# A change to a kernel

A Trainium2 kernel in Tile. Each change is traced through the code before it is run; then its result is given, and at the end why.

## The inputs

From the reference program:

~~~python
D_MODEL = 1024
BATCH = 1
SEQ = 256
DEPTH = 2
CHUNK = 64
Q_BLOCK = 128
EPS = 1e-6
MAX_OFFSET = 4096
HG_HEADS = 4
HG_DK = 128
HG_DV = 128
HG_WIDTH = HG_HEADS * HG_DV
MLA_HEADS = 8
MLA_NOPE = 64
MLA_ROPE = 32
MLA_V = 64
MLA_Q_LORA = 384
MLA_KV_LORA = 256
MLA_DQK = MLA_NOPE + MLA_ROPE
MLA_WIDTH = MLA_HEADS * MLA_V
ROPE_BASE = 10000.0
N_EXPERTS = 16
N_GROUPS = 4
EXPERTS_PER_GROUP = N_EXPERTS // N_GROUPS
TOPK_GROUPS = 1
TOP_K = 2
D_EXPERT = 512
IN_SIZES = (HG_HEADS * HG_DK,
            HG_HEADS * HG_DK,
            HG_HEADS * HG_DV,
            HG_WIDTH,
            MLA_Q_LORA,
            MLA_KV_LORA,
            MLA_ROPE,
            2 * D_MODEL)
IN_COLS = int(sum(IN_SIZES))
IN_SPLITS = tuple(int(v) for v in np.cumsum(IN_SIZES)[:-1])
GRID_W = 64
CTX_LEN = 256
N_MIXERS = 4
BLOCK = 128
WINDOW = 128
WIN_HEADS = 16
WIN_KV = 4
WIN_HD = 64
AX_HEADS = 8
AX_KV = 2
AX_HD = 128
ML_HEADS = 4
ML_DK = 128
ML_DV = 256
ML_CHUNK = 128
D_FF = 2816
def setup_inputs(seed=0):
    out = dict(first_inputs(seed))
    for name, value in second_inputs(seed + 1).items():
        if name != "x":
            out[name + "_2"] = value
    return out
def setup_inputs(seed=0):
    import zlib
    import numpy as np
    out = dict(_drawn_inputs(seed))
    spreads = {}
    factors = {'norm1_g': 3.889,
     'hg_lb_logits': 3.277,
     'hg_norm_g': 3.274,
     'q_norm_g': 3.676,
     'kv_norm_g': 5.863,
     'win_q_norm_2': 8.0,
     'win_k_norm_2': 8.0,
     'win_sink_2': 8.0}
    for name, (base, spread) in spreads.items():
        noise = np.random.default_rng([zlib.crc32(name.encode()), seed]).standard_normal(out[name].shape)
        drawn = base * np.exp(spread * noise) if base else spread * noise
        out[name] = jnp.asarray(drawn.astype(out[name].dtype))
    for name, factor in factors.items():
        out[name] = (out[name] * factor).astype(out[name].dtype)
    return out
~~~

## The kernel

This version passes the check below. Parts that the changes do not touch are left out, as marked.

~~~python
from contextlib import ExitStack, contextmanager, nullcontext
import numpy as np
import concourse.bass as bass
import concourse.tile as tile
from concourse import mybir
from concourse._compat import with_exitstack
F32 = mybir.dt.float32
F32R = mybir.dt.float32r
BF = mybir.dt.bfloat16
I32 = mybir.dt.int32
AF = mybir.ActivationFunctionType
OP = mybir.AluOpType
AX = mybir.AxisListType
PSUM = bass.MemoryType.PSUM
D = 1024
T = 256
KD = D // 128
EPS = 1e-6
NE = 16
SL = 64
# ... lines 21 to 43 left out
        at = sum(x.shape[1] for x in parts)
# ... lines 45 to 87 left out
def tile_kernel(ctx, tc, A, out, dbg=None, stop=None):
    nc = tc.nc
    uid = [0]
    def nm(p="t"):
        uid[0] += 1
        return f"{p}_{uid[0]}"
    def pool(name, bufs=1, space=None, es=ctx, side=None):
# ... lines 95 to 99 left out
        return es.enter_context(tc.tile_pool(reuse_waits="tile", **kw))
    def dump(name, ap):
        if dbg and name in dbg:
            nc.sync.dma_start(dbg[name], ap)
    const = pool("const")
    ring = pool("ring", bufs=6)
    def ctile(shape, dt=F32, name=None):
        n = name or nm("c")
        return const.tile(shape, dt, name=n, tag=n)
    V, S, G, PE = nc.vector, nc.scalar, nc.gpsimd, nc.tensor
# ... lines 110 to 125 left out
    def load_w(src, r0, kc, c0, n, q=None):
        w = wtile(kc, n)
        (q or nc.sync).dma_start(w, src[r0:r0 + kc * 128, c0:c0 + n].rearrange("(k p) n -> p k n", p=128))
        return w
# ... lines 130 to 146 left out
    def stage_rows(i, st, queue):
        at = 0
        for name, r in _ROWS[i]:
# ... lines 150 to 157 left out
            queue.dma_start(st[at:at + r], src)
            at += r
    tp_es = ExitStack()
    tp = pool("trig", 1, es=tp_es)
    first = [tp.tile([128, 128], F32, name=f"stage{i}") for i in range(2)]
    for i in range(2):
        stage_rows(i, first[i], nc.scalar)
    posi = tp.tile([128, T], I32, name="posi")
# ... lines 166 to 178 stand in the diff
    ident = C("ident")
    ones = ctile([128, 128], name="ones")
    V.memset(ones, 1.0)
    epsc = ctile([128, 1], name="epsc")
    V.memset(epsc, EPS)
    onec = ctile([128, 1], name="onec")
    V.memset(onec, 1.0)
    xT = ctile([128, KD, T], name="xT")
    cols = ctile([128, ncol], name="cols")
    cact = ctile([128, 24], name="cact")
# ... lines 189 to 195 left out
        S.activation(dst, x, AF.Exp, scale=-1.0)
        S.activation(dst, dst, AF.Ln, bias=1.0)
        S.activation(dst, dst, AF.Exp, scale=-1.0)
    flip = [0]
    def evac(dst, src):
        flip[0] ^= 1
        if flip[0]:
            V.tensor_copy(dst, src)
        else:
            S.copy(dst, src)
# ... lines 206 to 214 left out
        ps = pp.tile([128, 512], F32, name=nm("ps"), tag="ps")
# ... lines 216 to 224 left out
    for b, at, v in ((0, SLOTS - 1, 0), (1, SLOTS - 1, 1), (1, SLOTS + 15, 2)):
# ... lines 226 to 228 left out
            ps = par.tile([128, 512], F32, name=nm("ps"), tag="ps")
# ... lines 230 to 243 left out
        V.tensor_scalar(n_, n_, 12582912.0, None, op0=OP.add)
        V.tensor_scalar(n_, n_, 12582912.0, None, op0=OP.subtract)
# ... lines 246 to 271 left out
    lg = colr("hg_lb_logits", 0, 8).rearrange("p (l h) -> p l h", l=2)
# ... lines 273 to 292 left out
        bias = colr("ada_b" if blk == 0 else "ada_b_2", 48 * l, 48)
        m = mods[key]
        w = [[load_w(w_src, 512 * s, 4, 512 * js[i], 512) for s in range(2)] for i in range(n)]
        ps = P.tile([128, 512], F32, name=nm("ps"), tag="ad")
# ... lines 297 to 303 left out
        p2 = P.tile([128, 4, 128], F32, name=nm("ps"), tag="ad")
# ... lines 305 to 312 left out
        done.update((key, j) for j in js)
    def mod(key, part, k, v=0):
        assert (key, 2 * part + k // 4) in done
        return mods[key].t[:, v, 8 * part + k:8 * part + k + 1]
    def gain(key, part, gname, goff, name, v=0, t=None, half=None):
        hs = range(2) if half is None else (half,)
        assert {(key, 2 * part + h) for h in hs} <= done
        if t is None:
            t = ctile([128, KD], name=name)
        ks = slice(4 * hs[0], 4 * hs[-1] + 4)
        V.scalar_tensor_tensor(t[:, ks], mods[key].t[:, v, 8 * part:8 * part + 8][:, ks], 1.0, colr(gname, goff, KD)[:, ks], op0=OP.add,
                               op1=OP.mult)
        return t
    def rstd_of(sumps, n, dst):
        S.activation(dst, sumps, AF.Ln, scale=1.0 / n, bias=epsc[:dst.shape[0]])
        S.activation(dst, dst, AF.Exp, scale=-0.5)
# ... lines 329 to 333 left out
    rnorm = ctile([128, T], name="rnorm")
    class Stats:
        def __init__(self, pp, sq, at_once=False):
            self.ps = pp.tile([128, 512], F32, name=nm("ps"), tag="ps")
            self.sq, self.n, self.first = sq, 0, 0 if at_once else KD - 3
        def add(self, k):
            n = self.n
            self.n += 1
            sq = self.sq() if n else rnorm
            after_square(S.activation(sq, xT[:, k], AF.Square))
            if 0 < n <= self.first:
                V.tensor_tensor(rnorm, rnorm, sq, OP.add)
            if n >= self.first:
                PE.matmul(self.ps[:, :T], ones, rnorm if n == self.first else sq, start=(n == self.first), stop=(n == KD - 1))
            if n == KD - 1:
                rstd_of(self.ps[:, :T], D, rnorm)
    def norm_stats(x, pp, sp, also):
        ps = pp.tile([128, 512], F32, name=nm("ps"), tag="ps")
# ... lines 352 to 359 left out
    def split_act(hi, lo, src, lo_eng=None):
        S.copy(hi, src)
        (lo_eng or V).tensor_tensor(lo, src, hi.bitcast(F32), OP.subtract)
    def norm_split(x, gn, sh, pp, sp, w, hh=None, hl=None, before=None, late=None, r=None):
# ... lines 364 to 391 left out
            ps = pp.tile([128, 2, T], F32, name=nm("ps"), tag="ps")
# ... lines 393 to 421 left out
            t = hlp.tile([128, 1024], F32R, name=nm(p), tag="hl")[:, :n]
# ... lines 423 to 427 left out
    def split_to(hi, lo, raw, lo_eng=None):
        S.copy(hi, raw)
        (lo_eng or V).tensor_tensor(lo, raw, hi.bitcast(F32), OP.subtract)
    def split_w(raw, hlp, kc, widths=(128, 128), engs=(V, G)):
        r, at = [], 0
        for i, n in enumerate(widths):
            hi, lo = pair(hlp, (kc, n))
            split_to(hi, lo, raw[:, :, at:at + n], engs[i])
            r.append((hi, lo))
            at += n
        return r
# ... lines 439 to 442 left out
        PE.matmul(ps, wh, ah, start=start, stop=False, skip_group_check=True)
        PE.matmul(ps, wh, al, start=False, stop=False, skip_group_check=True)
        latest[0] = PE.matmul(ps, wl, ah, start=False, stop=stop, skip_group_check=True).ins
    def dense2(pp, ws, a, kc, k0=0, tag="mm"):
        ps = pp.tile([128, 2, T], F32, name=nm("mm"), tag=tag)
        for k in range(kc):
            for b, (wh, wl) in enumerate(ws):
                n = wh.shape[2]
                mm3(ps[:n, b], wh[:, k0 + k], wl[:, k0 + k], a[0](k), a[1](k), k == 0 and b == 0, k == kc - 1)
        return ps
    def dense_tok(pp, ws, hh, hl):
        ps = pp.tile([128, 2, 256], F32, name=nm("mm"), tag="mm")
        for k in range(KD):
            wh, wl = ws[k // 4]
            for t in range(2):
                ts = slice(128 * t, 128 * t + 128)
                mm3(ps[:, t], hh[:, k, ts], hl[:, k, ts], wh[:, k % 4], wl[:, k % 4], k == 0 and t == 0, k == KD - 1)
        return ps
    def weave(steps, fillers):
        fillers = list(fillers)
        for _ in steps:
# ... lines 464 to 467 left out
    def token_mix(l):
        key = (0, l)
        with ExitStack() as es:
# ... lines 471 to 479 left out
                def tile(self, shape, dt, name=None, tag=None, bufs=None, bufs_=bufs):
                    tag = {"sq": "t1", "rs": "t1", "adas": "ad", "s2": "t2", "p": "t2", "pT": "t2", "adar": "sm"}.get(tag, tag)
                    return (sq_ if tag in mixing else sp_).tile(shape, dt, name=name, tag=tag, bufs=bufs_[tag])
# ... lines 483 to 487 left out
                def tile(self, shape, dt, name=None, tag=None):
                    return pp.tile(shape, dt, name=name, tag=tag, bufs={"ps": 1, "ad": 1, "mm": 3, "lv": 2, "o": 1}[tag])
# ... lines 490 to 500 left out
            hh = hp.tile([128, KD, T], F32R, name="hh")
            hl = hp.tile([128, KD, T], F32R, name="hl")
# ... lines 503 to 595 left out
                ps = P.tile([128, 2, 2, 128], F32, name=nm("ps"), tag="ps")
# ... lines 597 to 641 left out
                        at = sp.tile([128, 128], F32, name=nm("at"), tag="at")
# ... lines 643 to 653 left out
                pn = P.tile([128, 2, T], F32, name=nm("ps"), tag="ps")
# ... lines 655 to 694 left out
                pq = P.tile([128, 2, T], F32, name=nm("ps"), tag="ps")
# ... lines 696 to 711 left out
            def queries(s):
                hi, lo = pair(hlp, (3, 2, 128))
                for d0, s0, n in ((0, 0, 96), (96, 80, 16), (112, 64, 16)):
                    split_to(hi[:, :, :, d0:d0 + n], lo[:, :, :, d0:d0 + n], M.rqs[s // 2][:, :, 2 * (s % 2):2 * (s % 2) + 2, s0:s0 + n])
                ps = dense2(P, [(hi[:, :, e], lo[:, :, e]) for e in range(2)], ca, 3)
                M.qx[s] = H()
                V.tensor_tensor(M.qx[s], ps, bc2(M.tb), OP.mult)
            def keys_values():
# ... lines 720 to 733 left out
                pr = P.tile([128, 2, 128], F32, name=nm("ps"), tag="ps")
# ... lines 735 to 742 left out
                for t in range(2):
                    ts = slice(128 * t, 128 * t + 128)
# ... lines 745 to 751 left out
            scale = float(96 ** -0.5)
            tiles = ((0, slice(0, 128)), (1, slice(128, 384)))
            def attend():
                for hb in range(4):
# ... lines 756 to 758 left out
                    for e in range(2):
# ... lines 760 to 768 left out
                        for t, sl in tiles:
                            S.activation(p_[:, sl], ps[:, sl], AF.Exp, scale=scale, bias=sm[:, 2 + t:3 + t],
                                         accum_out=sm[:, 4 + t:5 + t])
# ... lines 772 to 776 left out
                    for e in range(2):
                        hd = 2 * hb + e
                        pt = P.tile([128, 512], F32, name=nm("ps"), tag="ps")
# ... lines 780 to 785 left out
                        PE.matmul(o[:, 128:256], M.vt[1][:, 64 * hd:64 * hd + 64], pT[:, 256:384], start=False, stop=True,
                                  skip_group_check=True)
# ... lines 788 to 791 left out
            def branch_gate(n, j):
                ps = proj(2720 + 1024 * j, n, (V, G))
                x_ = sig[n, j] = H()
# ... lines 795 to 822 left out
            experts = Experts(l)
            oa, ob = [(lambda k, x=x: x[0][k // 2][:, k % 2], lambda k, x=x: x[1][k // 2][:, k % 2]) for x in ((oa_h, oa_l), (ob_h, ob_l))]
            mg_h, mg_l = [], []
            for n in range(4):
# ... lines 827 to 832 left out
                wab = split_w(rab, hlp, 8)
                pa = dense2(P, wab, oa, 4)
                V.tensor_tensor(sig[n, 0], sig[n, 0], pa, OP.mult)
                pb = dense2(P, wab, ob, 4, k0=4)
                V.tensor_tensor(sig[n, 1], sig[n, 1], pb, OP.mult)
                V.tensor_tensor(sig[n, 0], sig[n, 0], sig[n, 1], OP.add)
                ada(f"m{n}")
                experts.early()
                mg_h.append(H(dt=F32R))
                mg_l.append(H(dt=F32R))
# ... lines 843 to 854 stand in the diff
        def __init__(self, l):
            self.l, self.es, self.n = l, ExitStack(), 0
            self.order = [(0, 0, i) for i in range(4)]
            for e in range(1, NE):
                self.order += [(e, 0, i) for i in range(4)] + [(e - 1, 1, i) for i in range(2)]
            self.order += [(NE - 1, 1, i) for i in range(2)]
# ... lines 861 to 890 left out
    def moe(l, experts):
        key = (0, l)
        with ExitStack() as es:
            es.enter_context(experts.es)
            wts = experts.wts
            experts.turns(es)
            mp = pool("moe", 1, es=es)
            sp = pool("moes", 2, es=es)
            pp = pool("moep", 1, PSUM, es)
            def ps_(tag="gu", shape=(128, 512)):
                return pp.tile(list(shape), F32, name=nm("ps"), tag=tag, bufs={"gu": 2, "t": 1, "y": 1, "yT": 1}[tag])
            class PP:
# ... lines 903 to 924 stand in the diff
            be = sp.tile([128, 4, SL], F32, name=nm("be"), tag="heo", bufs=1).rearrange("p a b -> p (a b)")[:, 0:128].rearrange("p (n i j) -> p n i j", i=4, j=4)
            bg = mp.tile([128, 2, 4, 4], F32, name="bg")
            ws = mp.tile([128, 6, 8], F32, name="ws")
            pw6 = mp.tile([128, 8, 6], F32, name="pw6")
            mx = mp.tile([128, 2, 2], F32, name="mx")
            b4 = bi.rearrange("p t (g e) -> p (t g) e", e=4)
            g4 = ws[:, 4].rearrange("p (t g) -> p t g", t=2)
            def ahead(m, v):
                n = m.shape[1]
                V.tensor_tensor(m, v[:, :, :, None].to_broadcast([128, n, 4, 4]), v[:, :, None, :].to_broadcast([128, n, 4, 4]), OP.is_ge)
# ... lines 935 to 957 left out
            V.tensor_tensor(cmb, cmb, mx[:, 1][:, :, None].to_broadcast([128, 2, NE]), OP.mult)
            dump(f"cmb{l}", cmb)
            pc = ps_("t")
            PE.matmul(pc[:, 0:16], trib, mkb[:, 0], start=True, stop=True, skip_group_check=True)
            PE.matmul(pc[:, 16:32], onesb, mkb[:, 0], start=False, stop=False, skip_group_check=True)
            PE.matmul(pc[:, 16:32], trib, mkb[:, 1], start=False, stop=True, skip_group_check=True)
            PE.matmul(pc[:, 32:48], onesb, mkb[:, 0], start=False, stop=False, skip_group_check=True)
            PE.matmul(pc[:, 32:48], onesb, mkb[:, 1], start=False, stop=True, skip_group_check=True)
            cnt = mp.tile([1, NE], I32, name="cnt")
            V.tensor_copy(cnt, pc[0:1, 32:48])
# ... lines 968 to 981 stand in the diff
                    for k in range(k0, k0 + 2):
                        for t in range(2):
# ... lines 984 to 1005 stand in the diff
                PE.matmul(yT[:, 2 * i:2 * i + 2].rearrange("p a (b c) -> p (a b) c", c=128), zero, zero[:, None, :].to_broadcast([64, 4, 128]),
                          start=True, stop=False, skip_group_check=True)
            def gate_up(ps, xg, off, wg, wu, ks=range(KD)):
                for k in ks:
                    PE.matmul(ps[0:64], xg[:, k, off:off + SL], wg[k // 4][:, k % 4], start=(k == 0), stop=(k == KD - 1), skip_group_check=True)
                    m = PE.matmul(ps[64:128], xg[:, k, off:off + SL], wu[k // 4][:, k % 4], start=(k == 0), stop=(k == KD - 1), skip_group_check=True)
                return m
            def gate_up_few(ps, xg, off, wg, wu, ks=range(KD)):
                for k in ks:
                    for i, w in enumerate((wg, wu)):
# ... lines 1016 to 1020 left out
            def swiglu(ps, tag):
                n = ps.shape[1]
                x_ = sp.tile([128, 512], F32, name=nm("gx"), tag=tag, bufs=1)[64:128, 0:n]
# ... lines 1024 to 1026 left out
            def turn(x_, he):
                pt = ps_("t")
                for j in range(4):
                    PE.transpose(pt[:, SL * j:SL * j + SL], x_[:, 128 * j:128 * j + 128], ident[64:128, 64:128])
                V.tensor_copy(he, pt[:, :4 * SL].rearrange("p (j s) -> p j s", j=4))
            def turn_few(x_, he, pad=False):
                if pad:
                    V.memset(he[:, :, SL // 2:], 0.0)
                pt = ps_("t")
                for j in range(2):
                    PE.transpose(pt[:, SL * j:SL * j + SL], x_[:, 128 * j:128 * j + 128], ident[64:128, 64:128])
                V.tensor_copy(he[:, :, 0:SL // 2].rearrange("p (c j) s -> p j c s", c=2),
                              pt[:, :2 * SL].rearrange("p (j c s) -> p j c s", j=2, c=2))
# ... lines 1040 to 1055 stand in the diff
                    for g in range(4):
                        m = PE.matmul(py[32 * g:32 * g + 32, 0:256], he[:, j, 0:SL // 2], cut(e, j, g // 2)[:, 256 * (g % 2):256 * (g % 2) + 256],
                                      start=(j == 0), stop=(j == 3), skip_group_check=True)
                    if j == 1:
                        yield m.ins
                S.activation(y[0][:, 0:256], py[:, 0:256], AF.Copy, scale=w)
                V.scalar_tensor_tensor(y[1][:, 0:256], py[:, 0:256], w, y[0][:, 0:256].bitcast(F32), op0=OP.mult, op1=OP.subtract)
                for a in (0, 64):
                    b, r = slice(a + 32, a + 64), slice(a, a + 32)
                    S.activation(y[0][r, 256:512], py[b, 0:256], AF.Copy, scale=w[r])
                    V.scalar_tensor_tensor(y[1][r, 256:512], py[b, 0:256], w[r], y[0][r, 256:512].bitcast(F32), op0=OP.mult, op1=OP.subtract)
                yield m.ins
            def run(steps):
                for _ in steps:
                    pass
# ... lines 1071 to 1076 left out
            def beyond(e, w, level):
                at = SL if level == 1 else SL * level - SL // 2
                last = at + SL >= T
                if not last:
                    tc.mark_branch_hint_location(f"over{l}_{e}_{level}", "LikelyTaken", [mybir.EngineType.PE])
                po = sp.tile([128, 2], F32, name=nm("po"), tag="po", bufs=1)
                pg = sp.tile([128, 2, 2 * SL], F32R, name=nm("pg"), tag="pgo", bufs=1)
                for t in range(2):
                    V.tensor_scalar(po[:, t:t + 1], pos[:, t, e:e + 1], float(-at), None, op0=OP.add)
                    for h in range(2):
# ... lines 1087 to 1093 stand in the diff
                                      stop=(t == 1 and i == 1), skip_group_check=True)
                    (S.copy if h else V.tensor_copy)(xr[64 * h:64 * h + 64], ps[64 * h:64 * h + 64])
                yield
                ps = ps_("t")
# ... lines 1098 to 1107 stand in the diff
                yield
                ps = ps_("gu")
                m = (gate_up_few if level == 1 else gate_up)(ps, xo, 0, w[0], w[1])
                x_ = swiglu(ps[:, 0:256 if level == 1 else 512], "gxo")
# ... lines 1112 to 1130 stand in the diff
                    scatter(y_, tabs[i][0])
# ... lines 1132 to 1137 stand in the diff
                for t in range(2):
                    V.tensor_tensor(lists[g][:, t].rearrange("p (e s) -> p e s", s=SL), slots[:, None, :].to_broadcast([128, 4, SL]),
                                    pos[:, t, 4 * g:4 * g + 4, None].to_broadcast([128, 4, SL]), OP.is_equal)
            def features(g, ks):
                if g not in xgs:
                    xgs[g] = mp.tile([128, KD, 4 * SL], F32, name=nm("xg"), tag="b8", bufs=2)
                gather(xgs[g], lambda t: lists[g][:, t], ks)
# ... lines 1145 to 1147 left out
            for e in range(NE):
                g, j = divmod(e, 4)
                if j == 0:
                    _, counts = nc.values_load_multi_w_load_instructions(cnt[0:1, e:e + 4], min_val=0, max_val=T)
                if e == 4 and l:
                    experts.spare()
                experts.ahead(6 * e + 14 - experts.n)
                if l and e == NE - 1:
                    for f in win_loads:
                        rings.remove(ring)
                        rings.insert(0, ring)
                        win_raw.append(f())
                tc.mark_branch_hint_location(f"over{l}_{e}", "LikelyTaken", [mybir.EngineType.PE])
                w = (wts[e, 0][0::2], wts[e, 0][1::2])
# ... lines 1162 to 1185 stand in the diff
                def sq():
                    nsq[0] ^= 1
                    return sp.tile([128, 512], F32, name=nm("sq"), tag="gxo" if nsq[0] else "gx", bufs=1)[:, 0:T]
                st = Stats(P, sq, True)
# ... lines 1190 to 1196 stand in the diff
                    rs = sp.tile([128, 2], F32, name=nm("rs"), tag="wc" if t else "po", bufs=1)
                    S.activation(x2, win_raw[t], AF.Square, accum_out=rs[:, 0:1])
                    rstd_of(rs[:, 0:1], D, rs[:, 1:2])
                    V.tensor_scalar(win_raw[t], win_raw[t], rs[:, 1:2], None, op0=OP.mult)
            for h in range(2):
                fs = slice(256 * h, 256 * h + 256)
# ... lines 1203 to 1209 stand in the diff
                for i in range(2):
                    for k in range(2):
                        for q in range(2):
                            r = slice(64 * q, 64 * q + 64)
                            m = PE.matmul(yT[:, 4 * h + 2 * q + k], y_[i][r, fs][:, 128 * k:128 * k + 128], pt[r], start=False, stop=False,
                                          skip_group_check=True)
                for k in range(4 * h, 4 * h + 4):
                    V.scalar_tensor_tensor(xT[:, k], yT[:, k], mod(key, 5, k), xT[:, k], op0=OP.mult, op1=OP.add)
# ... lines 1218 to 1228 left out
    def win_attention(l, key):
        with ExitStack() as es:
            hp = pool("wh", 1, es=es)
            hlp = pool("whl", 12, es=es)
            wp = pool("wbig", 1, es=es)
# ... lines 1234 to 1243 left out
                def tile(self, shape, dt, name=None, tag=None):
                    tag = {"ad": "ps"}.get(tag, tag)
                    return pp.tile(shape, dt, name=name, tag=tag, bufs={"ps": 3, "mm": 4, "o": 1}[tag])
            P = PP()
            hh = hp.tile([128, KD, T], F32R, name="hh2")
            hl = hp.tile([128, KD, T], F32R, name="hl2")
            ch = hp.tile([128, KD, T], F32R, name="ch2")
            cl = hp.tile([128, KD, T], F32R, name="cl2")
            kh, kl = [wp.tile([128, 4, 2, T], F32R, name=n) for n in ("kh", "kl")]
# ... lines 1253 to 1262 left out
                ps = P.tile([128, 2, T], F32, name=nm("ps"), tag="ps")
# ... lines 1264 to 1273 left out
            h, hc = act(hh, hl), act(ch, cl)
            w_qkv = A["win_w_qkv_2"][0]
            raw = win_raw[3]
            wk = split_w(win_raw[2], hlp, 8)
            wv = [pair(hlp, (4, 256)) for _ in range(2)]
# ... lines 1279 to 1282 left out
            p2 = P.tile([128, 2, T], F32, name=nm("ps"), tag="ps")
# ... lines 1284 to 1300 left out
            gn = gain(key, 1, "norm_mix_2", 8 * l, f"gm_{l}")
# ... lines 1302 to 1306 left out
            dump("x_first", xT)
            cosw, sinw = C("cosw"), C("sinw")
            def bc2(x):
                return x[:, None, :].to_broadcast([128, 2, T])
            vt = wp.tile([128, 4, T], F32, name="vtw")
            def flat(x):
                return x.rearrange("p a b -> p (a b)")
            def head_norm(ps, gcol, turn):
                x = sp.tile([128, 2, T], F32, name=nm("xk"), tag="xk")
# ... lines 1316 to 1321 stand in the diff
                pn = P.tile([128, 2, T], F32, name=nm("ps"), tag="ps")
                PE.matmul(flat(pn), C("bd64"), flat(s_), start=True, stop=True)
                if turn:
                    b_ = sp.tile([128, 2, T], F32, name=nm("rb"), tag="sq")
                    V.tensor_tensor(b_, p2, bc2(sinw), OP.mult)
                    G.tensor_tensor(x, x, bc2(cosw), OP.mult)
# ... lines 1328 to 1355 stand in the diff
            for u in range(16):
                ada_fill(f"win.{u}", P, sp)
                hb, t = u // 2, u % 2
                kv = hb // 2
                ts = slice(128 * t, 128 * t + 128)
# ... lines 1361 to 1369 stand in the diff
                V.scalar_tensor_tensor(sm[:, 2:4], sm[:, 0:2], -scale, nsink[:, 2 * hb:2 * hb + 2], op0=OP.mult, op1=OP.min)
                p_ = [sp.tile([128, 512], F32, name=nm("pw"), tag="pw", bufs=4) for _ in range(2)]
                for e in range(2):
                    S.activation(p_[e], sc[e], AF.Exp, scale=scale, bias=sm[:, 2 + e:3 + e], accum_out=sm[:, 4 + e:5 + e])
                V.tensor_tensor(sm[:, 6:8], sm[:, 2:4], sink[:, 2 * hb:2 * hb + 2], OP.add)
# ... lines 1375 to 1378 left out
                for e in range(2):
# ... lines 1380 to 1383 left out
                    pt = P.tile([128, 4, 128], F32, name=nm("ps"), tag="ps")
# ... lines 1385 to 1392 left out
                for j in range(4):
                    for e in range(2):
                        PE.matmul(po[64 * e:64 * e + 64, 0:128], vt[:, j, 64 * kv:64 * kv + 64], pT[e][:, j], start=(j == 0), stop=(j == 3),
                                  skip_group_check=True)
# ... lines 1397 to 1400 left out
    def residual_dense(w_src, a, key, P, hlp, sq):
        a = act(*a)
        st = Stats(P, sq)
# ... lines 1404 to 1411 left out
        S.activation(dst, y, AF.Copy, scale=w(1))
        V.scalar_tensor_tensor(dst[:, 1:T], y[:, 0:T - 1], w(0), dst[:, 1:T], op0=OP.mult, op1=OP.add)
        V.scalar_tensor_tensor(dst[:, 0:T - 1], y[:, 1:T], w(2), dst[:, 0:T - 1], op0=OP.mult, op1=OP.add)
    def short_conv(l, key):
        with ExitStack() as es:
            hp = pool("sh", 1, es=es)
            hlp = pool("shl", 8, es=es)
# ... lines 1419 to 1421 left out
                def tile(self, shape, dt, name=None, tag=None):
                    tag = {"ad": "ps"}.get(tag, tag)
                    return pp.tile(shape, dt, name=name, tag=tag, bufs={"ps": 2, "mm": 6}[tag])
            P = PP()
            hh = hp.tile([128, KD, T], F32R, name="hh3")
            hl = hp.tile([128, KD, T], F32R, name="hl3")
            zh = hp.tile([128, KD, T], F32R, name="zh")
            zl = hp.tile([128, KD, T], F32R, name="zl")
            gn = gain(key, 1, "norm_mix_2", 8 * l, f"gm_{l}")
# ... lines 1431 to 1448 left out
    def conv_ffn(l, key):
        with ExitStack() as es:
            widen(es, 2)
            hp = pool("fh", 1, es=es)
            hlp = pool("fhl", 16, es=es)
# ... lines 1454 to 1456 left out
                def tile(self, shape, dt, name=None, tag=None):
                    tag = {"ad": "ps"}.get(tag, tag)
                    return pp.tile(shape, dt, name=name, tag=tag, bufs={"ps": 1, "mm": 3, "yT": 1}[tag])
            P = PP()
            hh = hp.tile([128, KD, T], F32R, name="hh4")
            hl = hp.tile([128, KD, T], F32R, name="hl4")
            gn = gain(key, 4, "norm_ffn_2", 8 * l, f"gf_{l}")
# ... lines 1464 to 1467 left out
            yT = pp.tile([128, KD, T], F32, name=nm("yT"), tag="yT")
            first = [True] * 4
            nb = FF // 128
            def down(g, zh, zl, wd):
                for k in range(2):
                    wdh, wdl = wd[k]
                    last = g + k == nb - 1
                    for n in range(KD):
                        ns = slice(128 * n, 128 * n + 128)
                        mm3(yT[:, n], wdh[:, ns], wdl[:, ns], zh[:, k], zl[:, k], first[n // 2], last)
                        first[n // 2] = False
# ... lines 1479 to 1516 left out
    done = set()
# ... lines 1518 to 1534 left out
                    ps = pp.tile([128, 512], F32, name=nm("ps"), tag="ps")
# ... lines 1536 to 1544 left out
        experts = token_mix(l)
# ... lines 1546 to 1549 left out
        key = (1, l)
# ... lines 1551 to 1576 left out
~~~

## The check

Each version is built for the chip and then run in the instruction-level simulator with its race detector on. The run must end, and the outputs must be finite and agree with the reference within bounds. A version can fail by a data race, a semaphore race, a deadlock, NaN or inf, wrong values, a read of memory that it has not written, or a refusal by the build. The simulator fills memory that was never written with NaN and refuses most reads of bytes that still belong to an earlier tile. Tile gives a tile its slot at its first write; tiles of one tag take their slots in the order in which the code first writes them, while other ready work may be reordered; a deadlock over slots is found when the kernel is built. The race detector takes semaphore waits and drains, with what follows from them, as order. Queue order serves between TensorE's matmuls and transposes, except in the row-tile case below; on another engine it does not order a compute instruction's write after an earlier compute instruction's read, whatever the distance. It also counts as data races, when nothing orders them, two engines on one PSUM bank and 32-partition quadrant, reads included; two matmuls from different row tiles of one tiling mode into one bank and quadrant; and two Pool instructions in which different Q7 cores both read or both write the same 16 partitions, the cores being counted from each operand's start partition. A wait on an engine's compute instruction covers its earlier compute instructions. Most reads of SBUF or PSUM bytes last written under another tensor's name are refused, padding included.

## Change 1, to the kernel above

~~~diff
--- before.py
+++ after.py
@@ -166,13 +166,15 @@
     nc.scalar.dma_start(posi, A["positions"][0:1, :].to_broadcast([128, T]))
     rbias = ctile([128, NE], name="rbias")
     sink = ctile([128, 16], name="sink")
-    wrt = ctile([128, KD, 2 * NE], name="wrt")
+    wrt = ctile([128, KD, NE], name="wrt")
+    wrg = ctile([128, KD, NE], name="wrg")
+    logit0 = ctile([128, NE], name="logit0")
+    lgs = ctile([128, 2, NE], name="lgs")
     wnorm = ctile([128, 2], name="wnorm")
     def later_rows():
         nc.sync.dma_start(rbias, A["router_bias"][None, :].to_broadcast([128, NE]))
         nc.sync.dma_start(sink, A["win_sink_2"].to_broadcast([128, 16]))
-        for j in range(2):
-            nc.sync.dma_start(wrt[:, :, NE * j:NE * j + NE], A["w_router"].rearrange("(k p) e -> p k e", p=128))
+        nc.sync.dma_start(wrt, A["w_router"].rearrange("(k p) e -> p k e", p=128))
         for j, n in enumerate(("win_q_norm_2", "win_k_norm_2")):
             for h in range(2):
                 nc.sync.dma_start(wnorm[64 * h:64 * h + 64, j:j + 1], A[n].rearrange("o d -> d o"))
@@ -843,12 +845,22 @@
                 split_act(mg_h[n], mg_l[n], sig[n, 0])
             mga = (lambda k: mg_h[k // 2][:, k % 2]), (lambda k: mg_l[k // 2][:, k % 2])
             st = Stats(P, lambda: sp.tile([128, T], F32, name=nm("sq"), tag="sq"))
+            lg = P.tile([128, 2, T], F32, name=nm("lg"), tag="o")[:, 0]
+            experts.gn = gain(key, 4, "norm2_g", 8 * l, f"gn2_{l}")
+            V.tensor_tensor(wrg, wrt, experts.gn[:, :, None].to_broadcast([128, KD, NE]), OP.mult)
+            for k in range(KD):
+                PE.matmul(lg[:, 64:64 + NE], mod(key, 3, k).to_broadcast([128, 128]), wrt[:, k], start=(k == 0), stop=(k == KD - 1), skip_group_check=True)
+            S.copy(logit0, lg[:, 64:64 + NE])
             for n in range(4):
                 ps = dense2(P, split_w(load_w(A["w_out"][l], 0, 8, 256 * n, 256), hlp, 8), mga, 8)
                 for e in range(2):
-                    V.scalar_tensor_tensor(xT[:, 2 * n + e], ps[:, e], mod(key, 2, 2 * n + e), xT[:, 2 * n + e], op0=OP.mult, op1=OP.add)
-                    st.add(2 * n + e)
+                    k = 2 * n + e
+                    V.scalar_tensor_tensor(xT[:, k], ps[:, e], mod(key, 2, k), xT[:, k], op0=OP.mult, op1=OP.add)
+                    st.add(k)
+                    for t in range(2):
+                        PE.matmul(lg[:, NE * t:NE * t + NE], xT[:, k, 128 * t:128 * t + 128], wrg[:, k], start=False, stop=(k == KD - 1), skip_group_check=True)
                 ada(f"o{n}")
+            S.copy(lgs, lg[:, 0:2 * NE].rearrange("p (t e) -> p t e", t=2))
         dump(f"x_tm{l}", xT)
         return experts
     class Experts:
@@ -903,22 +915,20 @@
                 def tile(self, shape, dt, name=None, tag=None):
                     return ps_("gu")
             P = PP()
-            hf = mp.tile([128, KD, T], F32, name="hf", tag="b8", bufs=2)
-            gn = gain(key, 4, "norm2_g", 8 * l, f"gn2_{l}")
-            norm_split(xT, gn, lambda k: mod(key, 3, k), P, sp, [hf[:, k] for k in range(KD)], r=rnorm)
-            dump(f"hf{l}", hf)
-            lgp = ps_("gu")
+            gn = experts.gn
+            xps = ps_("yT", (128, KD, T)).rearrange("p (t a) b -> p t (a b)", t=2)
             for k in range(KD):
-                g = k % 4
-                PE.matmul(lgp[32 * g:32 * g + 32, 0:T], wrt[:, k], hf[:, k], start=(k < 4), stop=(k >= 4), skip_group_check=True)
-            lgs = sp.tile([128, 512], F32, name=nm("lgs"), tag="gx", bufs=1)[:, 0:T]
-            S.copy(lgs, lgp[:, 0:T])
-            lgt = ps_("t")
-            for t in range(2):
-                PE.transpose(lgt[:, 128 * t:128 * t + 128], lgs[:, 128 * t:128 * t + 128], ident)
+                for t in range(2):
+                    PE.transpose(xps[:, t, 128 * k:128 * k + 128], xT[:, k, 128 * t:128 * t + 128], ident)
             rt = mp.tile([128, 4, 2, NE], F32, name="rt")
             sc_, bi, cmb, pos = (rt[:, i] for i in range(4))
-            V.tensor_reduce(sc_, lgt[:, 0:T].rearrange("p (t g e) -> p t e g", t=2, g=4)[:, :, 0:NE], axis=AX.X, op=OP.add)
+            rps = ps_("t")
+            for t in range(2):
+                PE.matmul(rps[:, t:t + 1], rnorm[0:1, 128 * t:128 * t + 128], ones[0:1, 0:1], start=(t == 0), stop=True, skip_group_check=True)
+            rtok = mp.tile([128, 2], F32, name="rtok")
+            V.tensor_copy(rtok, rps[:, 0:2])
+            for t in range(2):
+                V.scalar_tensor_tensor(sc_[:, t], lgs[:, t], rtok[:, t:t + 1], logit0, op0=OP.mult, op1=OP.add)
             V.tensor_scalar(sc_, sc_, CLAMP, None, op0=OP.max)
             sigmoid_(sc_, sc_)
             V.tensor_tensor(bi, sc_, rbias[:, None, :].to_broadcast([128, 2, NE]), OP.add)
@@ -968,14 +978,19 @@
             V.scalar_tensor_tensor(pos, pc[:, 0:32].rearrange("p (t e) -> p t e", t=2), 1.0, mkb, op0=OP.add, op1=OP.mult)
             ht = [mp.tile([128, 2, D], F32R, name=f"ht{i}") for i in range(2)]
             slots = C("slots")
-            for t in range(2):
-                for g in range(2):
-                    ps = ps_("gu")
-                    for k in range(4):
-                        PE.transpose(ps[:, 128 * k:128 * k + 128], hf[:, 4 * g + k, 128 * t:128 * t + 128], ident)
+            for g in range(2):
+                for t in range(2):
                     sl = slice(512 * g, 512 * g + 512)
-                    split_act(ht[0][:, t, sl], ht[1][:, t, sl], ps)
+                    S.activation(ht[0][:, t, sl], xps[:, t, sl], AF.Copy, scale=rtok[:, t:t + 1])
+                    V.scalar_tensor_tensor(ht[1][:, t, sl], xps[:, t, sl], rtok[:, t:t + 1], ht[0][:, t, sl].bitcast(F32), op0=OP.mult, op1=OP.subtract)
             tc.keep_in_program_order(S.preload_act_table_set("silu_and_others"))
+            def gained(dst, ps, k0, n):
+                for i in range(n):
+                    k = k0 + i
+                    if i % 2:
+                        S.activation(dst[:, k], ps[:, i], AF.Identity, scale=gn[:, k:k + 1], bias=mod(key, 3, k))
+                    else:
+                        V.tensor_scalar(dst[:, k], ps[:, i], gn[:, k:k + 1], mod(key, 3, k), op0=OP.mult, op1=OP.add)
             def gather(dst, cols_, ks):
                 for k0 in ks:
                     ps = ps_("gu")
@@ -984,22 +999,16 @@
                             for i in range(2):
                                 PE.matmul(ps[:, (k - k0) * T:(k - k0) * T + T], ht[i][:, t, 128 * k:128 * k + 128], cols_(t),
                                           start=(k == k0 and t == 0 and i == 0), stop=(t == 1 and i == 1), skip_group_check=True)
-                    evac(dst[:, k0:k0 + 2], ps.rearrange("p (k n) -> p k n", n=T))
-            def scatter_tab(pg, es_, wc, tabs, tag="t"):
-                m = len(es_)
-                n = m * SL
-                pw = sp.tile([128, 2, 2 * SL], F32, name=nm("pw"), tag="pw", bufs=1)
+                    gained(dst, ps.rearrange("p (k n) -> p k n", n=T), k0, 2)
+            def scatter_tab(pg, e, pt, w, tag="t"):
+                pw = sp.tile([128, 2, 2, SL], F32, name=nm("pw"), tag="pw", bufs=1)
                 ps = ps_(tag)
                 for t in range(2):
-                    V.tensor_tensor(pw[:, t, :n].rearrange("p (e s) -> p e s", e=m), pg(t).bitcast(F32).rearrange("p (e s) -> p e s", e=m),
-                                    cmb[:, t, es_[0]:es_[0] + m, None].to_broadcast([128, m, SL]), OP.mult)
-                    PE.transpose(ps[:n, 128 * t:128 * t + 128], pw[:, t, :n], ident)
+                    V.tensor_scalar(pw[:, t], pg(t).bitcast(F32)[:, None, :].to_broadcast([128, 2, SL]), cmb[:, t, e:e + 1], None, op0=OP.mult)
+                    PE.transpose(ps[:, 128 * t:128 * t + 128], pw[:, t].rearrange("p a b -> p (a b)"), ident)
                 j = sp.tile([128, T], BF, name=nm("jk"), tag="jk", bufs=1)
-                S.activation(j[:n], ps[:n, :T], AF.Copy, accum_out=wc[:n])
-                for i, (pt, w) in enumerate(tabs):
-                    for r in (0, 64):
-                        V.tensor_scalar(pt[r:r + 64], ps[SL * i:SL * i + SL, :T], 0.0, None, op0=OP.is_gt)
-                        V.tensor_copy(w[r:r + 64], wc[SL * i:SL * i + SL])
+                S.activation(j, ps[:, :T], AF.Copy, accum_out=w)
+                V.tensor_scalar(pt, ps[:, :T], 0.0, None, op0=OP.is_gt)
             yT = ps_("yT", (128, KD, T))
             for i in range(4):
                 zero = chunkb[64:128]
@@ -1040,16 +1049,19 @@
             def cut(e, j, h):
                 wd = wts[e, 1]
                 return wd[h][:, j] if e == NE - 1 else wd[j // 2][:, j % 2, 512 * h:512 * h + 512]
+            def down_mm(py, he, e, js):
+                for j in js:
+                    PE.matmul(py[0:64], he[:, j], cut(e, j, 0), start=(j == 0), stop=(j == 3), skip_group_check=True)
+                    m = PE.matmul(py[64:128], he[:, j], cut(e, j, 1), start=(j == 0), stop=(j == 3), skip_group_check=True)
+                return m.ins
+            def weighted(py, w, y):
+                S.activation(y[0], py, AF.Copy, scale=w)
+                V.scalar_tensor_tensor(y[1], py, w, y[0].bitcast(F32), op0=OP.mult, op1=OP.subtract)
             def down(he, e, w, y, tag):
                 py = ps_(tag)
-                for j in range(4):
-                    PE.matmul(py[0:64], he[:, j], cut(e, j, 0), start=(j == 0), stop=(j == 3), skip_group_check=True)
-                    m = PE.matmul(py[64:128], he[:, j], cut(e, j, 1), start=(j == 0), stop=(j == 3), skip_group_check=True)
-                    if j == 1:
-                        yield m.ins
-                S.activation(y[0], py, AF.Copy, scale=w)
-                V.scalar_tensor_tensor(y[1], py, w, y[0].bitcast(F32), op0=OP.mult, op1=OP.subtract)
-                yield m.ins
+                m = down_mm(py, he, e, range(4))
+                weighted(py, w, y)
+                yield m
             def down_few(he, e, w, y, tag):
                 py = ps_(tag)
                 for j in range(4):
@@ -1087,7 +1099,7 @@
                         V.tensor_scalar(pg[:, t, SL * h:SL * h + SL], slots, po[:, t:t + 1], None, op0=OP.is_equal)
                 xr = sp.tile([128, 512], F32, name=nm("xr"), tag="gxo", bufs=1)
                 for h in range(2):
-                    ps = ps_("y" if h else "gu")
+                    ps = ps_("y" if h and level == 1 else "gu")
                     for t in range(2):
                         for i in range(2):
                             PE.matmul(ps, pg[:, t], ht[i][:, t, 512 * h:512 * h + 512], start=(t == 0 and i == 0),
@@ -1098,10 +1110,12 @@
                 for j in range(4):
                     PE.transpose(ps[:, 128 * j:128 * j + 128], xr[:, 128 * j:128 * j + 128], ident)
                 xo = sp.tile([128, KD, SL], F32, name=nm("xo"), tag="xo", bufs=1)
-                evac(xo.rearrange("p (h j) s -> p j h s", h=2), ps.rearrange("p (j h s) -> p j h s", j=4, h=2))
+                for h in range(2):
+                    for j in range(4):
+                        gained(xo, ps[:, 128 * j + SL * h:128 * j + SL * h + SL][:, None], 4 * h + j, 1)
                 ptl = sp.tile([128, T], F32R, name=nm("pto"), tag="pto", bufs=1)
                 wc = sp.tile([128, 2], F32, name=nm("wc"), tag="wc", bufs=1)
-                scatter_tab(lambda t: pg[:, t, 0:SL], [e], wc[:, 0:1], [(ptl, wc[:, 1:2])])
+                scatter_tab(lambda t: pg[:, t, 0:SL], e, ptl, wc[:, 1:2])
                 if level == 1:
                     for r in (32, 96):
                         G.memset(wc[r:r + 32, 1:2], 0.0)
@@ -1112,19 +1126,15 @@
                 yield m.ins
                 he = sp.tile([128, 4, SL], F32, name=nm("heo"), tag="heo", bufs=1)
                 (turn_few if level == 1 else turn)(x_, he)
-                y = [sp.tile([128, 512], F32R, name=nm("yo"), tag=f"yo{i}", bufs=1) for i in range(2)]
-                if level == 1:
-                    for i in range(2):
-                        still(y[i])
+                y = y_
                 for m in (down_few if level == 1 else down)(he, e, wc[:, 1:2], y, "gu"):
                     pass
-                yield m
                 scatter(y, ptl)
                 if not last:
                     with tc.If(counts[e % 4] > (at + SL // 2 if level == 1 else at + SL), label=f"over{l}_{e}_{level}"):
                         run(beyond(e, w, level + 1))
             tabs = {}
-            he_ = mp.tile([128, 4, SL], F32, name="he")
+            he = {}
             y_ = [mp.tile([128, 512], F32R, name=f"y{i}") for i in range(2)]
             def place(i):
                 if i >= 0:
@@ -1132,6 +1142,8 @@
             def still(y):
                 for r in (32, 96):
                     G.tensor_scalar(y[r:r + 32, 256:512].rearrange("p (a b) -> p a b", a=2), ident[r:r + 32, None, :].to_broadcast([32, 2, 128]), 0.0, None, op0=OP.mult)
+            for i in range(2):
+                still(y_[i])
             lists = {}
             def places(g):
                 lists[g] = mp.tile([128, 2, 4 * SL], F32R, name=nm("PG"), tag="PG", bufs=1)
@@ -1162,24 +1174,33 @@
                 ps = ps_("gu")
                 gate_up(ps, xgs[g], SL * j, w[0], w[1])
                 x_ = swiglu(ps, "gx")
-                place(e - 2)
+                tabs[e] = (mp.tile([128, T], F32R, name=nm("PT"), tag="PT", bufs=3), sp.tile([128, 1], F32, name=nm("w2"), tag="w2", bufs=3))
+                scatter_tab(lambda t: lists[g][:, t, SL * j:SL * j + SL], e, *tabs[e])
+                he[e] = mp.tile([128, 4, SL], F32, name=nm("he"), tag="he", bufs=2)
+                py = ps_("y") if e else None
+                def second(js):
+                    if e:
+                        down_mm(py, he[e - 1], e - 1, js)
+                with tc.If(counts[j] > SL, label=f"over{l}_{e}") as longer:
+                    more = beyond(e, w, 1)
+                    next(more)
+                    place(e - 2)
+                    next(more)
+                    turn(x_, he[e])
+                    second((0, 1))
+                    next(more)
+                    second((2, 3))
+                    run(more)
+                with longer.Else():
+                    place(e - 2)
+                    turn(x_, he[e])
+                    second(range(4))
                 if e:
-                    for _ in down(he_, e - 1, tabs[e - 1][1], y_, "y"):
-                        pass
-                turn(x_, he_)
-                if e % 2 == 0:
-                    for i in (e, e + 1):
-                        tabs[i] = (mp.tile([128, T], F32R, name=nm("PT"), tag="PT", bufs=3),
-                                   sp.tile([128, 1], F32, name=nm("w2"), tag="w2", bufs=3))
-                    wc = sp.tile([128, 1], F32, name=nm("wp"), tag="wp")
-                    scatter_tab(lambda t: lists[g][:, t, SL * j:SL * j + 2 * SL], [e, e + 1], wc, [tabs[e], tabs[e + 1]], "gu")
+                    weighted(py, tabs[e - 1][1], y_)
                 if g < 3 and j >= 2:
                     if j == 2:
                         places(g + 1)
                     features(g + 1, range(4 * j - 8, 4 * j - 4, 2))
-                with tc.If(counts[j] > SL, label=f"over{l}_{e}"):
-                    for _ in beyond(e, w, 1):
-                        pass
             place(NE - 2)
             if l == 0:
                 nsq = [0]
@@ -1190,7 +1211,7 @@
             pt, w = tabs[NE - 1]
             if l:
                 mark = sp.tile([128, 1], F32, name=nm("mark"), tag="wp")
-                with tc.issue_after(S.copy(mark, he_[:, 0, 0:1]).ins):
+                with tc.issue_after(S.copy(mark, he[NE - 1][:, 0, 0:1]).ins):
                     exp_ln_tables()
                 for t in range(2):
                     x2 = sp.tile([128, D], BF, name=nm("x2"), tag="gxo" if t else "gx", bufs=1)
@@ -1203,7 +1224,7 @@
                 py = ps_("t" if h else "y")[:, 0:256]
                 for j in range(4):
                     for q in range(2):
-                        PE.matmul(py[64 * q:64 * q + 64], he_[:, j], cut(NE - 1, j, h)[:, 256 * q:256 * q + 256], start=(j == 0), stop=(j == 3),
+                        PE.matmul(py[64 * q:64 * q + 64], he[NE - 1][:, j], cut(NE - 1, j, h)[:, 256 * q:256 * q + 256], start=(j == 0), stop=(j == 3),
                                   skip_group_check=True)
                 ev = S.activation(y_[0][:, fs], py, AF.Copy, scale=w)
                 V.scalar_tensor_tensor(y_[1][:, fs], py, w, y_[0][:, fs].bitcast(F32), op0=OP.mult, op1=OP.subtract)
@@ -1316,6 +1337,7 @@
                 S.activation(x, ps, AF.Copy, scale=gcol)
                 s_ = sp.tile([128, 2, T], F32, name=nm("hs"), tag="hs")
                 S.activation(s_, ps, AF.Square)
+                yield
                 if turn:
                     p2 = P.tile([128, 2, T], F32, name=nm("ps"), tag="ps")
                     PE.matmul(flat(p2), C("swap"), flat(x), start=True, stop=True)
@@ -1328,28 +1350,54 @@
                     V.tensor_tensor(x, x, b_, OP.add)
                 rstd_of(pn, 64, s_)
                 V.tensor_tensor(x, x, s_, OP.mult)
-                return x
-            for c, (a, th, tl) in ((1, (hc, ch, cl)), (0, (h, hh, hl))):
-                ps = dense2(P, wk, a, 8)
-                x_ = head_norm(ps, wnorm[:, 1:2], c == 0)
+                yield x
+            qs = [x.rearrange("p (a b) t -> p a b t", b=2) for x in (ch, cl)]
+            def keys(c, a):
+                x = head_norm(dense2(P, wk, a, 8), wnorm[:, 1:2], c == 0)
+                next(x)
+                yield
+                x_ = next(x)
                 for p in range(2):
                     ph = slice(64 * p, 64 * p + 64)
                     for d in (p, 1 - p):
                         S.copy(kh[64 * d:64 * d + 64, p:4:2, c], x_[ph])
                     for d in range(2):
                         V.tensor_tensor(kl[64 * d:64 * d + 64, p:4:2, c], x_[ph], kh[ph, p:4:2, c].bitcast(F32), OP.subtract)
-                evac(vt[:, 2 * c:2 * c + 2], dense_tok(P, wv, th, tl))
+                yield
+            def queries(i, w):
+                g, s = divmod(i, 2)
+                x = head_norm(dense2(P, w, h, 8), wnorm[:, 0:1], True)
+                next(x)
+                yield
+                x_ = next(x)
+                for p in range(2):
+                    ph, pl = slice(64 * p, 64 * p + 64), slice(64 - 64 * p, 128 - 64 * p)
+                    hi = qs[g][ph, 2 * s:2 * s + 2, p]
+                    S.copy(hi, x_[ph])
+                    V.tensor_tensor(qs[g][pl, 2 * s:2 * s + 2, p], x_[ph], hi.bitcast(F32), OP.subtract)
+                yield
+            def wq(i):
+                return split_w(load_w(w_qkv, 0, 8, 256 * i, 256), hlp, 8, engs=(V, V))
+            k1 = keys(1, hc)
+            next(k1)
+            evac(vt[:, 2:4], dense_tok(P, wv, ch, cl))
+            next(k1)
+            k0 = keys(0, h)
+            next(k0)
+            w = wq(0)
+            evac(vt[:, 0:2], dense_tok(P, wv, hh, hl))
+            next(k0)
             ada_fill("win.k", P, sp)
-            qs = [x.rearrange("p (a b) t -> p a b t", b=2) for x in (ch, cl)]
-            for g in range(2):
-                for s in range(2):
-                    ps = dense2(P, split_w(load_w(w_qkv, 0, 8, 512 * g + 256 * s, 256), hlp, 8), h, 8)
-                    x_ = head_norm(ps, wnorm[:, 0:1], True)
-                    for p in range(2):
-                        ph, pl = slice(64 * p, 64 * p + 64), slice(64 - 64 * p, 128 - 64 * p)
-                        hi = qs[g][ph, 2 * s:2 * s + 2, p]
-                        S.copy(hi, x_[ph])
-                        V.tensor_tensor(qs[g][pl, 2 * s:2 * s + 2, p], x_[ph], hi.bitcast(F32), OP.subtract)
+            behind = None
+            for i in range(4):
+                q = queries(i, w)
+                next(q)
+                if i < 3:
+                    w = wq(i + 1)
+                if behind:
+                    next(behind)
+                behind = q
+            next(behind)
             scale = 0.125
             nsink = wp.tile([128, 16], F32, name="nsink")
             V.tensor_scalar(nsink, sink, -1.0, None, op0=OP.mult)
@@ -1361,9 +1409,9 @@
                 sc = [P.tile([128, 512], F32, name=nm("mm"), tag="mm") for _ in range(2)]
                 sm = sp.tile([128, 16], F32, name=nm("smw"), tag="smw", bufs=4)
                 for e in range(2):
-                    qe, pe = qs[hb // 4][:, hb % 4, e, ts], slice(64 * e, 64 * e + 64)
+                    qe = qs[hb // 4][:, hb % 4, e, ts]
                     PE.matmul(sc[e], qe, kh[:, kv].rearrange("p a b -> p (a b)"), start=True, stop=False, skip_group_check=True)
-                    PE.matmul(sc[e], qe[pe], kl[pe, kv].rearrange("p a b -> p (a b)"), start=False, stop=False, skip_group_check=True)
+                    PE.matmul(sc[e], qe, kl[:, kv].rearrange("p a b -> p (a b)"), start=False, stop=False, skip_group_check=True)
                 for e in range(2):
                     PE.matmul(sc[e][:, 128 * (1 - t):128 * (1 - t) + 128], identb, bandb[:, t], start=False, stop=True, skip_group_check=True)
                     V.tensor_reduce(sm[:, e:e + 1], sc[e], axis=AX.X, op=OP.max)
~~~

### Trace

1. The hunks in order.
 - Constants: `wrt` halves to [128,8,16]; `wrg`, `logit0` and `lgs` are added; one DMA fills `wrt`.
 - `token_mix`: router logits accumulate in `lg`, tag "o", beside the output projection.
 - `moe` head: `hf` goes; `xps` (tag "yT"), `rps` (tag "t") and `rtok` arrive.
 - `ht` now holds x·rnorm, and `gained` applies gain and shift after the gather.
 - `scatter_tab` handles one expert, with doubled slots.
 - `down` is split into `down_mm` and `weighted`.
 - `beyond`: "y" serves only at level 1; `y = y_`; the per-call `still` goes.
 - `he` becomes two buffers; `still(y_[i])` runs once.
 - The main loop gains an If/Else around `place`, `turn` and `second`.
 - Window attention becomes generators, and `kl` is read over 128 partitions.

2. Do the logits in `lg` survive sharing a bank? `lg[:, 64:80]` starts at k=0, which clears the bits of the whole 2 KiB bank, and ends at k=7. At k=0 of the second group, columns 0:16 and 16:32 have clear bits, so `start=False` overwrites; k=1..7 add. This is what the Trainium skill's page on PSUM states: a matmul without first_mm overwrites where the bit is clear. `S.copy(logit0, ...)` reads before later writes to that bank, and Tile serializes the pair of engines. Numbers: x·gn·w summed, times rnorm, plus shift·w, equals the old logit.

3. Who writes the operands? `wrg` comes from `wrt` (DMA) and `experts.gn`. `mod(key, 3, k)` and the gain of part 4 assert membership in `done` earlier than before; the schedule of `ada("m{n}")` against `ada("o{n}")` is left out, so nothing is concluded. `lgs` is written after k=7, `rnorm` by `st.add(7)`.

4. `rtok`: K=1, M=128, N=1 matmuls put `rnorm[0, 128t+m]` in column t. Column 1 has a clear bit after t=0's start. Both use row tile 0. `rnorm` is equal on all partitions because `ones` is all ones. Closed.

5. `xps` as [128,2,1024] covers four banks; each transpose takes 128 columns and crosses none. It shares tag "yT" (one slot) with `yT`. All its readers, the four pairs forming `ht`, precede the first zeroing matmul of `yT`, so no slot cycle appears. Banks: gu 2, t 1, y 1, yT 4, making 8.

6. `gained` on an empty slot gives shift, where it formerly gave 0. Does that leak? The slot's `w` is the row sum of zeros, so `weighted` makes y 0, and `pt` is 0 there as well. In `beyond`, the old map (j h s) to (h j) s gives k=4h+j from columns 128j+64h; the new slices do exactly that. Two fp32 pointer scalars share a dtype; Identity needs no special table set.

7. `scatter_tab`: `pw[:, t]` is [128,2,64], with both halves equal; the transpose gives 128 rows, so `pt` and `w` are complete on both halves in one write each. Tags PT and w2 have three slots. At e=3 the new table takes e=0's slot, last used for `pt` by `place(0)` at e=2 and for `w` at e=1. At e=15, e=12's was placed at e=14. No cycle.

8. If branch at e=2, tag "y" with one slot: `beyond` writes "y" at h=1, `S.copy` reads it, then `second((0, 1))` first-writes `py`. `weighted` reads `py` after the If. A nested level 2 asks for "gu" instead of "y", so it does not wait on the held `py`. "gu" has two slots and its uses are each evacuated in turn. With e=0, `py` is None and `second` does nothing.

9. `he` with two slots: e=2 takes e=0's slot, whose reader was `second` at e=1. Both arms write `he[e]` and read `he[e-1]`; at e=15 the final block reads `he[15]`.

10. Is `y_` safe to share? At e the order is `place(e-2)`, then the overflow writes and scatters `y_`, then `weighted` writes it. The third `next` stops after `swiglu`, before `down_few`, and `place` came earlier. Order holds.

11. Contents of `y_` at level 1: `down_few` writes columns 0:256 on all rows and columns 256:512 on rows 0:32 and 64:96 only. Rows 32:64 and 96:128 of columns 256:512 were zeroed per call; now only once at the start. From e=2 on they hold `weighted` data of an earlier expert. They are finite, so no NaN. Do they reach the sum? `scatter` multiplies by `ptl` rows 32:64, which stand for positions 96..127 of expert e. Those rows are 0 when the count is at most 96. Above 96 they hold ones, and `w` zeroed by `G.memset(wc[r:r + 32, 1:2], 0.0)` does not scale these stale columns. Thus an expert e≥2 above 96 of 256 tokens could get wrong values. The mean count is 256·2/16=32; the printed lines do not give the counts. The hazard depends on data.

12. Window attention. `wq(0)` brings `hlp` to 4+4+4=12 split tiles; `wq(1)` reuses `wk`'s slots after `keys(0, h)` issued its dense product, `wq(2)` those of `wv`. `ch` and `cl` become `qs` only after `keys(1, hc)` and `dense_tok(P, wv, ch, cl)`. Two `xk` and `hs` tiles are live while `behind` waits; their pool's buffer count is left out. PSUM from `dense2` is read before the first yield.

13. Full `kl`: both d halves are written for each p and c, so all 128 rows exist. The product adds lo·kl to hi·kl, a closer result than before. Full K also keeps one row tile with the `kh` matmul into the same bank.

14. Space: two "yo" tiles go and `he` gains one 1 KiB slot; growth is negative in `moe` and about 192 bytes in constants.

15. Weighing. No ordering or slot fault is found on the printed lines. The riskiest new access is the read of stale `y_` rows 32:64 and 96:128, columns 256:512, closed by zero rows of `ptl` only while counts stay at or below 96. With a mean of 32 that is the likelier case, though not assured. The forecast is a pass, with wrong values as the main alternative.

Verdict before the run: it passes the check (chance of passing: 60 in 100).

### Result

The version was refused by the build.

~~~text
AddressConflictError: PSUM address conflict at byte 14336: <flattened_from_branch:kernel_body:6:14336:16384> (collapsed span of a nested block) overlaps tile ps_1072_6802 [14336:16384); writes=['I-6875', 'I-6876', 'I-6877', 'I-6878', 'I-6915', 'I-6916', 'I-6917', 'I-6918', 'I-7290', 'I-7291', 'I-7292', 'I-7293', 'I-7294', 'I-7295', 'I-7296', 'I-7297'], release=['I-33467'], and both can be live at once: neither is done with these bytes (a tile released, other memory past its last access) before every write of the other, as ordered by dependencies, and they are not in branches that exclude each other (incomparable start values — items at one key must form a chain (totally ordered starts)). Other memory read before any write counts as live from the program start. To fix, place one of them at other bytes, or, unless one is memory allocated before this TileContext began, make the l
  line 1621, in kernel: with tile.TileContext(nc) as tc:
~~~

## Trying a fix

Bytes 14336 to 16384 are one 2 KiB PSUM bank. The listed writes of `ps_1072_6802` are 4 + 4 + 8 matmuls: `second((0, 1))`, `second((2, 3))` and, under `Else`, `second(range(4))`. So the tile is `py`, tag "y", one slot. The other party is the collapsed span of a block. Inside the `If`, `beyond` at level 1 takes "y" for its `h` = 1 product before `py` is first written there, and `py` lives on to `weighted`. Collapsed, the block's use cannot be ordered against writes inside it. Moving `second` into the arms set this off. The message is cut after "make the l". A branch-local tile must not use the slot of `py`; "gu" serves, since `h` = 0 and deeper levels use it. Step 11's stale `y_` cells also need zeroing at level 1.

~~~diff
--- before.py
+++ after.py
@@ -1100,5 +1100,5 @@
                 xr = sp.tile([128, 512], F32, name=nm("xr"), tag="gxo", bufs=1)
                 for h in range(2):
-                    ps = ps_("y" if h and level == 1 else "gu")
+                    ps = ps_("gu")
                     for t in range(2):
                         for i in range(2):
@@ -1128,4 +1128,7 @@
                 (turn_few if level == 1 else turn)(x_, he)
                 y = y_
+                if level == 1:
+                    for i in range(2):
+                        still(y[i])
                 for m in (down_few if level == 1 else down)(he, e, wc[:, 1:2], y, "gu"):
                     pass
~~~

No tile local to a branch uses tag "y" any more, so the slot holds only `py` and the final product. The two "gu" slots suffice: each product is copied to `xr` before a third is needed, and `gate_up` was read by `swiglu` before the `If`. Banks stay at 8. The restored `still` calls follow `place(e - 2)` and precede `down_few`. `he[e]`, also first written in both arms, or the window part may hide another fault; a pass is somewhat likelier. Chance of passing: 66 in 100.

The patched version passed the check.

The run confirms that taking `beyond` off tag "y" cures the refusal, and inside the arm it adds only the wait for a "gu" slot and the order that the restored `still` writes bring. It gives up the third bank for the level 1 products and the saving of per-call `still`. By the code, a late expert with a count above 96 can need the `still` hunk. The loop `still(y_[i])` before the main loop is now redundant. The patched version was not run on a chip.

## Why change 1 failed

The rule that decides the case comes from the message: a nested block's memory collapses to one span, and two holders of the same bytes that are not in branches that exclude each other must form a chain. `py` starts inside that block and outlives it, so neither comes wholly first. Within the arm, program order is sound: the `xr` copy reads the branch's own tile before `second((0, 1))` writes.

In the kernel before the change, the "y" tile of `down` was written and evacuated before the If, so the nested "y" tile simply followed it.

On a chip. The build refuses this version, so no program exists and nothing reaches a chip.

The trace in hindsight. Step 8 visited the right place and closed it wrongly. It traced "`beyond` writes "y" at h=1, `S.copy` reads it, then `second((0, 1))` first-writes `py`" and took order inside the arm as enough. It assumed without checking that a one-slot handover could happen in the middle of a branch although the new holder lives on past it.

Step 15 then carried the error on in "No ordering or slot fault is found on the printed lines".

The patched version zeroes the stale `y_` columns of step 11 again at level 1. Its pass does not show that these inputs needed it: the counts are not printed, and a count above 96 at a late expert was not run as a separate test.

To carry over. When a change first writes a tile inside If/Else arms and reads it after them, check whether either arm also takes a slot of the same tag, above all with one buffer: the build compares the branch as one collapsed span with the tile that outlives it.
